# A change to a kernel

A Trainium2 kernel in Tile. Each change is traced through the code before it is run; then its result is given, and at the end why.

## The inputs

From the reference program:

~~~python
D_MODEL = 1024
BATCH = 1
SEQ = 256
DEPTH = 2
MIX_WIDTH = D_MODEL
GM_HEADS = 4
GM_WIDTH = MIX_WIDTH // 2
GM_HEAD_DIM = GM_WIDTH // GM_HEADS
GM_CHUNK = 128
GLA_HEADS = 4
GLA_WIDTH = MIX_WIDTH - GM_WIDTH
GLA_DV = GLA_WIDTH // GLA_HEADS
GLA_KEY_WIDTH = GLA_WIDTH // 2
GLA_DK = GLA_KEY_WIDTH // GLA_HEADS
GLA_GATE_RANK = 16
GLA_TAU = 16.0
GLA_CHUNK = 64
IN_COLS = 2 * GM_WIDTH + 2 * GLA_KEY_WIDTH + 2 * GLA_WIDTH + GLA_GATE_RANK
D_FF = 2816
N_EXPERTS = 8
TOP_K = 2
D_FF_EXPERT = 3584
N_DENSE = (DEPTH + 1) // 2
N_MOE = DEPTH // 2
LN_EPS = 1e-5
RMS_EPS = 1e-6
DEEPNORM_ALPHA = (2 * DEPTH) ** 0.25
DEEPNORM_BETA = (8 * DEPTH) ** -0.25
kernel_name = 'hybrid_gmlp_gla_deepnorm_moe'
_drawn_inputs = setup_inputs
def setup_inputs(seed: int = 0) -> dict:
    key = jax.random.key(seed)
    ks = jax.random.split(key, 22)
    nrm = jax.random.normal
    f32 = jnp.float32
    D = D_MODEL
    return {
        'x': nrm(ks[0], (BATCH, SEQ, D), f32),
        'w_in': nrm(ks[1], (DEPTH, D, IN_COLS), f32) * D ** -0.5,
        'gm_ws': nrm(ks[2], (DEPTH, GM_HEADS, GM_CHUNK, GM_CHUNK), f32) * GM_CHUNK ** -0.5,
        'gm_bs': 1.0 + 0.1 * nrm(ks[3], (DEPTH, GM_HEADS, GM_CHUNK), f32),
        'gm_ln_g': 1.0 + 0.1 * nrm(ks[4], (DEPTH, GM_WIDTH), f32),
        'gm_ln_b': 0.02 * nrm(ks[5], (DEPTH, GM_WIDTH), f32),
        'gla_wa2': nrm(ks[6], (DEPTH, GLA_GATE_RANK, GLA_KEY_WIDTH), f32) * GLA_GATE_RANK ** -0.5,
        'gla_ba': 0.1 * nrm(ks[7], (DEPTH, GLA_KEY_WIDTH), f32),
        'gla_norm_g': 1.0 + 0.1 * nrm(ks[8], (DEPTH, GLA_WIDTH), f32),
        'w_out': nrm(ks[9], (DEPTH, MIX_WIDTH, D), f32) * MIX_WIDTH ** -0.5 * DEEPNORM_BETA,
        'ln_mix_g': 1.0 + 0.1 * nrm(ks[10], (DEPTH, D), f32),
        'ln_mix_b': 0.02 * nrm(ks[11], (DEPTH, D), f32),
        'ffn_w_gate': nrm(ks[12], (N_DENSE, D, D_FF), f32) * D ** -0.5,
        'ffn_w_up': nrm(ks[13], (N_DENSE, D, D_FF), f32) * D ** -0.5,
        'ffn_w_down': nrm(ks[14], (N_DENSE, D_FF, D), f32) * D_FF ** -0.5 * DEEPNORM_BETA,
        'router_w': nrm(ks[15], (N_MOE, D, N_EXPERTS), f32) * D ** -0.5,
        'exp_w_gate': nrm(ks[16], (N_MOE, N_EXPERTS, D, D_FF_EXPERT), f32) * D ** -0.5,
        'exp_w_up': nrm(ks[17], (N_MOE, N_EXPERTS, D, D_FF_EXPERT), f32) * D ** -0.5,
        'exp_w_down': nrm(ks[18], (N_MOE, N_EXPERTS, D_FF_EXPERT, D), f32) * D_FF_EXPERT ** -0.5 * DEEPNORM_BETA,
        'ln_ffn_g': 1.0 + 0.1 * nrm(ks[19], (DEPTH, D), f32),
        'ln_ffn_b': 0.02 * nrm(ks[20], (DEPTH, D), f32),
    }
def setup_inputs(seed=0):
    import zlib
    import numpy as np
    out = dict(_drawn_inputs(seed))
    spreads = {}
    factors = {'gm_ln_b': 8.0, 'gla_ba': 5.099}
    for name, (base, spread) in spreads.items():
        noise = np.random.default_rng([zlib.crc32(name.encode()), seed]).standard_normal(out[name].shape)
        drawn = base * np.exp(spread * noise) if base else spread * noise
        out[name] = __import__('jax').numpy.asarray(drawn.astype(out[name].dtype))
    for name, factor in factors.items():
        out[name] = (out[name] * factor).astype(out[name].dtype)
    return out
~~~

## The kernel

This version passes the check below.

~~~python
from contextlib import ExitStack
import concourse.bass as bass
import concourse.tile as tile
from concourse import mybir
from concourse.masks import make_identity
from concourse._compat import with_exitstack
F32 = mybir.dt.float32
F32R = mybir.dt.float32r
I32 = mybir.dt.int32
AF = mybir.ActivationFunctionType
ALU = mybir.AluOpType
AX = mybir.AxisListType
P = 128
D = 1024
KT = D // P
DEPTH = 2
H = 4
FF = 2816
FE = 3584
NE = 8
ALPHA = float((2 * DEPTH) ** 0.25)
LN_EPS = 1e-5
RMS_EPS = 1e-6
TAU = 16.0
NS = 15
NX = 2
NR = 6
NC = 3
NQ = 5
NB2 = 13
NB1 = 7
NBT = 15
LEAD = 18
LEAD_E = 8
@with_exitstack
def trunk(ctx: ExitStack, tc: tile.TileContext, x, w_in, gm_ws, gm_bs, gm_ln_g, gm_ln_b, gla_wa2, gla_ba,
          gla_norm_g, w_out, ln_mix_g, ln_mix_b, ffn_g, ffn_u, ffn_d, router_w, exp_g, exp_u, exp_d,
          ln_ffn_g, ln_ffn_b, out):
    nc = tc.nc
    x = x[0]
    out = out[0]
    const = ctx.enter_context(tc.tile_pool(name="const", bufs=1))
    wt = ctx.enter_context(tc.tile_pool(name="wt", bufs=1))
    act = ctx.enter_context(tc.tile_pool(name="act", bufs=2))
    mix_only = ctx.enter_context(ExitStack())
    mix = mix_only.enter_context(tc.tile_pool(name="mix", bufs=1))
    ps_y = ctx.enter_context(tc.tile_pool(name="psy", bufs=4, space=bass.MemoryType.PSUM))
    ps_w = ctx.enter_context(tc.tile_pool(name="psw", bufs=4, space=bass.MemoryType.PSUM))
    def f4(name, dt=F32, shape=(P, D)):
        return act.tile(list(shape), dt, tag="f4", name=name, bufs=2)
    def s2(name, dt=F32, shape=(P, 512)):
        return act.tile(list(shape), dt, tag="s2", name=name, bufs=NB2)
    def s1(name, dt=F32, shape=(P, 256)):
        return mix.tile(list(shape), dt, tag="s1", name=name, bufs=NB1)
    def tiny(name, n, dt=F32):
        return act.tile([P, n], dt, tag="tiny", name=name, bufs=NBT, padded_shape=[P, 32])
    def psy(name, shape=(P, 512), dt=F32):
        return ps_y.tile(list(shape), dt, tag="y", name=name)
    def psw(name, shape=(P, 512), dt=F32):
        return ps_w.tile(list(shape), dt, tag="w", name=name)
    ctx.enter_context(tc.manual_schedule())
    xf = [f4(f"xin{tb}") for tb in range(2)]
    nc.sync.dma_start(xf[0], x[0:P, :])
    warm = const.tile([P, 1], F32, name="warm")
    nc.vector.memset(warm, 0.0)
    nc.scalar.activation(warm, warm, AF.Gelu)
    ident = const.tile([P, P], F32, name="ident")
    make_identity(nc, ident)
    tri = s2("tri")[:, 0:P]
    nc.gpsimd.memset(tri, 1.0 / TAU)
    nc.gpsimd.affine_select(tri, tri, pattern=[[1, P]], compare_op=ALU.is_ge, fill=0.0, base=0,
                            channel_multiplier=-1)
    nc.gpsimd.memset(tri[0:64, 64:128], 0.0)
    suf = s2("suf")[:, 0:P]
    nc.gpsimd.memset(suf, 1.0 / TAU)
    nc.gpsimd.affine_select(suf, suf, pattern=[[-1, P]], compare_op=ALU.is_ge, fill=0.0, base=-1,
                            channel_multiplier=1)
    nc.gpsimd.memset(suf[64:128, 0:64], 0.0)
    cmask = const.tile([P, 2], F32, name="cmask")
    nc.gpsimd.memset(cmask, 0.0)
    nc.gpsimd.memset(cmask[0:64, 0:1], 1.0)
    nc.gpsimd.memset(cmask[64:128, 1:2], 1.0)
    tri_r = mix.tile([P, P], F32R, name="tri_r")
    nc.vector.tensor_copy(tri_r, tri)
    suf_r = mix.tile([P, P], F32R, name="suf_r")
    nc.vector.tensor_copy(suf_r, suf)
    cind_r = const.tile([P, 2], F32R, name="cind_r")
    nc.vector.tensor_scalar(cind_r, cmask, 1.0 / TAU, None, op0=ALU.mult)
    mask_i = tri_r.bitcast(I32)
    mhalf = const.tile([P, 4], F32, name="mhalf")
    nc.gpsimd.memset(mhalf, -0.5)
    qbd = []
    scT = []
    for tb in range(2):
        t = mix.tile([P, 2, 2, P], F32, name=f"qbd{tb}")
        nc.gpsimd.memset(t, 0.0)
        qbd.append(t)
        t = mix.tile([P, H, P], F32, name=f"scT{tb}")
        nc.gpsimd.memset(t, 0.0)
        scT.append(t)
    idle = list(range(NS))
    room = [wt] * NS
    class Stream:
        def __init__(self):
            self.plan, self.index, self.parts, self.raw, self.held = [], {}, {}, {}, {}
            self.loaded = self.split = self.freed = 0
            self.hold = False
            self.now = self.at = 0
            self.lead, self.reserve = LEAD, NR
        def add(self, key, src, a, b, pieces=1, ticks=4):
            self.index[key] = len(self.plan)
            self.plan.append((src, a, b, pieces, self.at))
            self.at += ticks
        def cols(self, key, w, c0, n, pieces=(1, 1), ticks=None):
            v = w[:, c0:c0 + n].rearrange("(k p) n -> p k n", p=P)
            kk = 2048 // n
            for u in range(KT // kk):
                self.add((*key, u), v[:, u * kk:u * kk + kk, :], kk, n, pieces[u], ticks or kk)
        def rows(self, key, w, r0, ticks=4):
            self.add(key, w[r0:r0 + 256, :].rearrange("(k p) n -> p k n", p=P), 2, D, 1, ticks)
        def slot(self, name, dt, a, b):
            n = idle.pop(0)
            t = room[n].tile([P, 2048], dt, tag=f"w{n}", name=name)
            return t[:, 0:a * b].rearrange("p (a b) -> p a b", a=a), n
        def load(self):
            i = self.loaded
            src, a, b, pieces, _ = self.plan[i]
            self.raw[i] = r, _ = self.slot(f"r{i}", F32, a, b)
            n = a // pieces
            for q in range(0, a, n):
                nc.sync.dma_start(r[:, q:q + n, :], src[:, q:q + n, :])
            self.loaded += 1
        def convert(self):
            for _ in self.converting():
                pass
        def converting(self):
            i = self.split
            src, a, b, pieces, _ = self.plan[i]
            if i == self.loaded:
                self.load()
            r, slot = self.raw.pop(i)
            h, sh = self.slot(f"h{i}", F32R, a, b)
            l, sl = self.slot(f"l{i}", F32R, a, b)
            n = a // pieces
            for q in range(0, a, n):
                split(h[:, q:q + n, :], l[:, q:q + n, :], r[:, q:q + n, :])
                yield
            idle.append(slot)
            self.parts[i] = h, l
            self.held[i] = sh, sl
            self.split += 1
        def pump(self, most=100, lead=None):
            lead = lead or self.lead
            while True:
                while self.loaded < len(self.plan) and (
                        len(idle) > 1 + max(0, self.freed + self.reserve - self.split)):
                    self.load()
                if not most or self.split == len(self.plan) or len(idle) < 2:
                    break
                if self.plan[self.split][4] > self.now + lead:
                    break
                self.convert()
                most -= 1
        def get(self, key):
            i = self.index[key]
            while self.split <= i:
                self.convert()
            return self.parts[i]
        def free(self, key):
            assert self.index[key] == self.freed, (key, self.index[key], self.freed)
            self.parts.pop(self.freed)
            idle.extend(self.held.pop(self.freed))
            self.freed += 1
    W = Stream()
    class Task:
        def __init__(self, gen):
            self.gen, self.wait, self.over = gen, 0, False
            side.append(self)
            self.step()
        def step(self):
            try:
                self.wait = next(self.gen)
            except StopIteration:
                self.over = True
        def finish(self):
            while not self.over:
                self.step()
    side = []
    def tick(n=1):
        for _ in range(n):
            for t in list(side):
                if not t.over:
                    t.wait -= 1
                    if t.wait <= 0:
                        t.step()
            side[:] = [t for t in side if not t.over]
            W.now += 1
            W.pump(0 if W.hold else 100)
    def mm3(ps, xh, xl, wh, wl, start, stop):
        nc.tensor.matmul(ps, xh, wh, start=start, stop=False)
        nc.tensor.matmul(ps, xh, wl, start=False, stop=False)
        nc.tensor.matmul(ps, xl, wh, start=False, stop=stop)
    def split(dst_h, dst_l, src):
        nc.scalar.activation(dst_h, src, AF.Copy)
        nc.vector.tensor_tensor(dst_l, src, dst_h.bitcast(F32), op=ALU.subtract)
    def bcast(v, n):
        return v.rearrange("(o n) -> o n", o=1).broadcast_to([P, n])
    def load_gb(g, b, nm):
        r = []
        for v, n in ((g, "g"), (b, "b")):
            r.append([])
            for hf in range(2):
                t = s2(f"{n}{nm}{hf}")
                nc.gpsimd.dma_start(t, bcast(v[hf * 512:hf * 512 + 512], 512))
                r[-1].append(t)
        return r
    def rsqrt(dst, src, eps, n):
        nc.vector.tensor_scalar(dst, src, eps, None, op0=ALU.add)
        nc.gpsimd.tensor_tensor(dst, dst, mhalf[:, 0:n], op=ALU.pow)
    def norm(y, st, gt, bt, nm):
        mv = tiny(f"mv{nm}", 2)
        nc.vector.bn_aggr(mv, st)
        rs = tiny(f"rs{nm}", 1)
        rsqrt(rs, mv[:, 1:2], LN_EPS, 1)
        for hf in range(2):
            s = slice(hf * 512, hf * 512 + 512)
            nc.vector.scalar_tensor_tensor(y[:, s], y[:, s], mv[:, 0:1], gt[hf], op0=ALU.subtract, op1=ALU.mult)
            nc.vector.scalar_tensor_tensor(y[:, s], y[:, s], rs, bt[hf], op0=ALU.mult, op1=ALU.add)
    def to_T(tb, nm, xT):
        xh = act.tile([P, KT, P], F32R, tag="xh", name=f"xh{nm}{tb}")
        xl = act.tile([P, KT, P], F32R, tag="xl", name=f"xl{nm}{tb}")
        xT[tb] = xh, xl
        for hf in range(2):
            tp = psw(f"tp{nm}{tb}{hf}", (P, 4, P))
            for j in range(4):
                c = (hf * 4 + j) * P
                nc.tensor.transpose(tp[:, j, :], xf[tb][:, c:c + P], ident)
            split(xh[:, hf * 4:hf * 4 + 4, :], xl[:, hf * 4:hf * 4 + 4, :], tp)
            if hf == 0:
                yield 2
    def ln_T(py, tb, gb, nm, xT, lag, release):
        W.hold = True
        st = tiny(f"st{nm}{tb}", 12)
        for hf in range(2):
            s = slice(hf * 512, hf * 512 + 512)
            nc.vector.scalar_tensor_tensor(xf[tb][:, s], xf[tb][:, s], ALPHA, py[tb][hf], op0=ALU.mult, op1=ALU.add)
            nc.vector.bn_stats(st[:, hf * 6:hf * 6 + 6], xf[tb][:, s])
        norm(xf[tb], st, *gb, f"{nm}{tb}")
        if tb == 1:
            W.pump(1, 100)
        yield lag
        yield from to_T(tb, nm, xT)
        if release:
            W.hold = False
            W.pump()
    def boundary(mm, py, gb, nm, xT, release=True):
        W.lead = 100
        mm(0)
        W.lead = LEAD
        t0 = Task(ln_T(py, 0, gb, nm, xT, 8, False))
        mm(1)
        t0.finish()
        return Task(ln_T(py, 1, gb, nm, xT, 10, release))
    def products(keys, xT, n, nm, done, ready=None, paired=False):
        if paired:
            for i, key in enumerate(keys):
                ps = [psw(f"{nm}{i}{tb}") for tb in range(2)]
                for u in range(2):
                    wh, wl = W.get((*key, u))
                    for tb in range(2):
                        xh, xl = xT[tb]
                        for j in range(4):
                            k = 4 * u + j
                            mm3(ps[tb], xh[:, k, :], xl[:, k, :], wh[:, j, :], wl[:, j, :], k == 0, k == KT - 1)
                            tick()
                        if u == 1:
                            done(i, tb, ps[tb])
                    W.free((*key, u))
            return
        for tb in range(2):
            if tb == 1 and ready is not None:
                ready.finish()
            for i, key in enumerate(keys):
                p = psw(f"{nm}{i}{tb}")
                kk = 2048 // n
                for u in range(KT // kk):
                    wh, wl = W.get((*key, u))
                    xh, xl = xT[tb]
                    for j in range(kk):
                        k = u * kk + j
                        mm3(p[:, 0:n], xh[:, k, :], xl[:, k, :], wh[:, j, :], wl[:, j, :], k == 0, k == KT - 1)
                        tick()
                    if tb == 1:
                        W.free((*key, u))
                done(i, tb, p)
    def transposed_parts(sg, nm, kt):
        tp = psw(f"th{nm}", (P, 4, P))
        for j in range(kt):
            nc.tensor.transpose(tp[:, j, :], sg[:, j * P:(j + 1) * P], ident)
        ch = act.tile([P, 4, P], F32R, tag="ch", name=f"ch{nm}", bufs=4)
        cl = act.tile([P, 4, P], F32R, tag="cl", name=f"cl{nm}", bufs=4)
        split(ch[:, 0:kt, :], cl[:, 0:kt, :], tp[:, 0:kt, :])
        return ch, cl
    def row_mm(py, key, ck, cl, first, last):
        wh, wl = W.get(key)
        for j in range(2):
            for hf in range(2):
                s = slice(hf * 512, hf * 512 + 512)
                mm3(py[hf], ck[:, j, :], cl[:, j, :], wh[:, j, s], wl[:, j, s], first and j == 0, last and j == 1)
            tick(2)
    wa_h, wa_l, wa2 = [], [], []
    stage = const.tile([P, P], F32, name="stage")
    nc.gpsimd.memset(stage, 0.0)
    cols = const.tile([P, H * DEPTH], F32, name="cols")
    def column_vectors():
        stp = psy("stp", (P, P))
        nc.tensor.transpose(stp, stage, ident)
        nc.vector.tensor_copy(cols, stp[:, 0:H * DEPTH])
    def bs_col(l, h):
        return cols[:, H * l + h:H * l + h + 1]
    def small_weights(l, queue, lag):
        t = s2(f"wa{l}", F32, (P, KT, 16))
        queue.dma_start(t, w_in[l, :, 2560:2576].rearrange("(k p) n -> p k n", p=P))
        t2 = mix.tile([17, 256], F32, tag="wa2", name=f"wa2_{l}")
        queue.dma_start(t2[0:16, :], gla_wa2[l])
        queue.dma_start(t2[16:17, :], gla_ba[l:l + 1, :])
        th = mix.tile([P, KT, 16], F32R, tag="wah", name=f"wah{l}")
        tl = mix.tile([P, KT, 16], F32R, tag="wal", name=f"wal{l}")
        yield lag
        split(th, tl, t)
        wa_h.append(th)
        wa_l.append(tl)
        wa2.append(t2)
    rw_h = const.tile([P, KT, NE], F32R, name="rw_h")
    rw_l = const.tile([P, KT, NE], F32R, name="rw_l")
    def router_weights():
        t = s2("rw", F32, (P, KT, NE))
        nc.gpsimd.dma_start(t, router_w[0].rearrange("(k p) n -> p k n", p=P))
        yield 40
        split(rw_h, rw_l, t)
    def mixer_plan(l):
        if l == 0:
            W.cols(("qk", l), w_in[l], 1024, 512, (4, 2), 8)
            W.cols(("v", l), w_in[l], 1536, 512, ticks=8)
        else:
            W.cols(("qk", l), w_in[l], 1024, 512)
            W.cols(("v", l), w_in[l], 1536, 512)
            W.at += 16
        W.cols(("gv", l), w_in[l], 512, 512)
        W.cols(("gu", l), w_in[l], 0, 512)
        W.at += 16
        W.cols(("og", l), w_in[l], 2048, 512)
        W.at += 8
        W.rows(("wo", l, 0), w_out[l], 0, 8)
        for u in range(1, 4):
            W.rows(("wo", l, u), w_out[l], u * 256)
        W.at += 12
    def mixer_small(l, queue):
        gmg = s2(f"gmg{l}")
        gmb = s2(f"gmb{l}")
        wsn = s2(f"wsn{l}", F32, (P, H, P))
        ngb = s2(f"ngb{l}")
        queue.dma_start(gmg, bcast(gm_ln_g[l], 512))
        queue.dma_start(gmb, bcast(gm_ln_b[l], 512))
        queue.dma_start(wsn, gm_ws[l].rearrange("h t s -> t h s"))
        queue.dma_start(ngb, bcast(gla_norm_g[l], 512))
        nc.gpsimd.affine_select(wsn, wsn, pattern=[[0, H], [-1, P]], compare_op=ALU.is_ge, fill=0.0, base=0,
                                channel_multiplier=1)
        return gmg, gmb, wsn, ngb
    def mixer(l, xT, small, ready, nxT):
        gmg, gmb, wsn, ngb = small
        wsT = s2(f"wsT{l}", F32, (P, H, P))
        pms = [None, None]
        cat = [[None, None], [None, None]]
        tasks = {}
        def gated(i, tb, p):
            if i == 0:
                tasks["gv", tb] = Task(gated_v(tb, p))
            else:
                tasks["gu", tb] = Task(gated_u(tb, p))
        def gated_v(tb, p):
            gv = s2(f"gv{l}{tb}")
            nc.scalar.activation(gv, p, AF.Gelu)
            st = tiny(f"gst{l}{tb}", 24)
            mv = tiny(f"gmv{l}{tb}", 8)
            rs = tiny(f"grs{l}{tb}", 4)
            for h in range(H):
                nc.vector.bn_stats(st[:, h * 6:h * 6 + 6], gv[:, h * P:(h + 1) * P])
            for h in range(H):
                nc.vector.bn_aggr(mv[:, 2 * h:2 * h + 2], st[:, h * 6:h * 6 + 6])
            rsqrt(rs, mv.rearrange("p (h t) -> p h t", t=2)[:, :, 1], LN_EPS, 4)
            for h in range(H):
                s = slice(h * P, (h + 1) * P)
                nc.vector.scalar_tensor_tensor(gv[:, s], gv[:, s], mv[:, 2 * h:2 * h + 1], gmg[:, s],
                                               op0=ALU.subtract, op1=ALU.mult)
            for h in range(H):
                s = slice(h * P, (h + 1) * P)
                nc.vector.scalar_tensor_tensor(gv[:, s], gv[:, s], rs[:, h:h + 1], gmb[:, s],
                                               op0=ALU.mult, op1=ALU.add)
            if tb == 0:
                yield 4
                if l == 0:
                    column_vectors()
                tp = psy(f"wst{l}", (P, H, P))
                for h in range(H):
                    nc.tensor.transpose(tp[:, h, :], wsn[:, h, :], ident)
                nc.scalar.activation(wsT, tp, AF.Copy)
                yield 8
            else:
                yield 12
            pm = psy(f"pm{l}{tb}", (P, H, P))
            for h in range(H):
                nc.tensor.matmul(pm[:, h, :], wsT[:, h, :], gv[:, h * P:(h + 1) * P], start=True, stop=True)
            pms[tb] = pm
        def gated_u(tb, p):
            gu = s2(f"gu{l}{tb}")
            nc.scalar.activation(gu, p, AF.Gelu)
            yield 5
            tasks["gv", tb].finish()
            for h in range(H):
                s = slice(h * P, (h + 1) * P)
                nc.vector.scalar_tensor_tensor(gu[:, s], pms[tb][:, h, :], bs_col(l, h), gu[:, s],
                                               op0=ALU.add, op1=ALU.mult)
            yield 4
            cat[tb][0] = transposed_parts(gu, f"a{l}{tb}", 4)
        pqk = [None, None]
        vs = [None, None]
        ons = [None, None]
        def attend(i, tb, p):
            if i == 0:
                pqk[tb] = p
            else:
                vs[tb] = s2(f"v{l}{tb}")
                nc.scalar.activation(vs[tb], p, AF.Copy)
        def attention():
            yield 5 if l else 14
            z = psy(f"z{l}", (P, 2, 256))
            for tb in range(2):
                if tb == 1:
                    yield 6
                    if ready is not None:
                        ready.finish()
                xh, xl = xT[tb]
                pa = psy(f"pa{l}{tb}", (16, P))
                for k in range(KT):
                    mm3(pa, wa_h[l][:, k, :], wa_l[l][:, k, :], xh[:, k, :], xl[:, k, :], k == 0, k == KT - 1)
                aT = s1(f"aT{l}{tb}", F32, (17, P))
                nc.gpsimd.memset(aT, 1.0)
                nc.vector.tensor_copy(aT[0:16, :], pa)
                yield 5
                nc.tensor.matmul(z[:, tb, :], aT, wa2[l], start=True, stop=True)
            e = s2(f"e{l}", F32, (P, 2, 256))
            la = s2(f"la{l}", F32, (P, 2, 256))
            lh = s2(f"lh{l}", F32R, (P, 2, 256))
            ll = s2(f"ll{l}", F32R, (P, 2, 256))
            nc.scalar.activation(e, z, AF.Abs)
            nc.scalar.activation(e, e, AF.Exp, scale=-1.0)
            nc.scalar.activation(e, e, AF.Ln, bias=1.0)
            nc.vector.scalar_tensor_tensor(la, z, 0.0, e, op0=ALU.min, op1=ALU.subtract)
            split(lh, ll, la)
            yield 12
            pd = psy(f"pd{l}", (P, 2, 4))
            ebss, einvs = [], []
            for tb in range(2):
                pb = psy(f"pb{l}{tb}")
                for i, m in enumerate((tri_r, suf_r)):
                    o = pb[:, i * 256:i * 256 + 256]
                    nc.tensor.matmul(o, m, lh[:, tb, :], start=True, stop=False)
                    nc.tensor.matmul(o, m, ll[:, tb, :], start=False, stop=True)
                for p in range(2):
                    o = pd[:, tb, p * 2:p * 2 + 2]
                    nc.tensor.matmul(o, lh[:, tb, p * P:p * P + P], cind_r, start=True, stop=False)
                    nc.tensor.matmul(o, ll[:, tb, p * P:p * P + P], cind_r, start=False, stop=True)
                ebs = s2(f"ebs{l}{tb}")
                nc.scalar.activation(ebs, pb, AF.Exp)
                einv = s1(f"einv{l}{tb}")
                nc.scalar.activation(einv, pb[:, 0:256], AF.Exp, scale=-1.0)
                ebss.append(ebs)
                einvs.append(einv)
            dec = tiny(f"dec{l}", 8)
            nc.scalar.activation(dec, pd.rearrange("p a b -> p (a b)"), AF.Exp)
            yield 3
            qks, kdms, kTs = [], [], []
            for tb in range(2):
                ebs = ebss[tb]
                qk = s2(f"qkd{l}{tb}")
                nc.vector.scalar_tensor_tensor(qk[:, 0:256], pqk[tb][:, 0:256], 0.125, ebs[:, 0:256],
                                               op0=ALU.mult, op1=ALU.mult)
                nc.vector.tensor_tensor(qk[:, 256:512], pqk[tb][:, 256:512], einvs[tb], op=ALU.mult)
                kdm = s2(f"kdm{l}{tb}", F32, (P, 2, 256))
                for c in range(2):
                    if tb == 1 and c == 1:
                        continue
                    nc.vector.scalar_tensor_tensor(kdm[:, c, :], pqk[tb][:, 256:512], cmask[:, c:c + 1],
                                                   ebs[:, 256:512], op0=ALU.mult, op1=ALU.mult)
                qks.append(qk)
                kdms.append(kdm)
            for tb in range(2):
                yield 4
                pt = psy(f"qkT{l}{tb}")
                for j in range(4):
                    nc.tensor.transpose(pt[:, j * P:(j + 1) * P], qks[tb][:, j * P:(j + 1) * P], ident)
                kT = s1(f"kT{l}{tb}", F32, (P, 2, P))
                nc.scalar.activation(kT.rearrange("p a b -> p (a b)"), pt[:, 256:512], AF.Copy)
                for hh in range(2):
                    r = slice(64 * hh, 64 * hh + 64)
                    nc.scalar.activation(qbd[tb][r, :, hh, :], pt[r, 0:256].rearrange("p (a b) -> p a b", a=2),
                                         AF.Copy)
                kTs.append(kT)
            S = [None] * 4
            for c in range(3):
                tb = c // 2
                pk = psy(f"kv{l}{c}", (P, 2, 256))
                for p in range(2):
                    nc.tensor.matmul(pk[:, p, :], kdms[tb][:, c % 2, p * P:p * P + P],
                                     vs[tb][:, p * 256:p * 256 + 256], start=True, stop=True)
                s = s1(f"S{l}{c}", F32, (P, 2, P))
                for hh in range(2):
                    r = slice(64 * hh, 64 * hh + 64)
                    if c == 0:
                        nc.vector.tensor_copy(s[r], pk[r, :, hh * P:hh * P + P])
                    else:
                        for p in range(2):
                            d = tb * 4 + p * 2 + c % 2
                            nc.vector.scalar_tensor_tensor(s[r, p, :], S[c][r, p, :], dec[r, d:d + 1],
                                                           pk[r, p, hh * P:hh * P + P], op0=ALU.mult, op1=ALU.add)
                S[c + 1] = s
                yield 2
            for tb in range(2):
                psc = psy(f"sc{l}{tb}", (P, H, P))
                for p in range(2):
                    nc.tensor.matmul(psc[:, 2 * p:2 * p + 2, :], kTs[tb][:, p, :], qbd[tb][:, p, :, :],
                                     start=True, stop=True)
                nc.vector.copy_predicated(scT[tb], mask_i.unsqueeze(1).to_broadcast([P, H, P]), psc)
            for tb in range(2):
                yield 3
                po = psy(f"o{l}{tb}", (P, H, P))
                for h in range(H):
                    p, hh = divmod(h, 2)
                    for c in (2 * tb, 2 * tb + 1):
                        r = slice(64 * (c % 2), 64 * (c % 2) + 64)
                        nc.tensor.matmul(po[r, h, :], scT[tb][:, h, r], vs[tb][:, h * P:(h + 1) * P], start=True,
                                         stop=c == 0)
                        if c > 0:
                            nc.tensor.matmul(po[r, h, :], qbd[tb][:, p, hh, r], S[c][:, p, :], start=False, stop=True)
                sq = s2(f"sq{l}{tb}", F32, (P, H, P))
                nc.scalar.activation(sq, po, AF.Square)
                ms = tiny(f"ms{l}{tb}", 4)
                nc.vector.tensor_reduce(ms, sq, axis=AX.X, op=ALU.add)
                nc.vector.tensor_scalar(ms, ms, 1.0 / P, RMS_EPS, op0=ALU.mult, op1=ALU.add)
                nc.gpsimd.tensor_tensor(ms, ms, mhalf, op=ALU.pow)
                on = s2(f"on{l}{tb}", F32, (P, H, P))
                for h in range(H):
                    nc.vector.scalar_tensor_tensor(on[:, h, :], po[:, h, :], ms[:, h:h + 1],
                                                   ngb[:, h * P:(h + 1) * P], op0=ALU.mult, op1=ALU.mult)
                ons[tb] = on
        def out_gate(i, tb, p):
            tasks["og", tb] = Task(gate_o(tb, p))
        def gate_o(tb, p):
            sg = s2(f"sg{l}{tb}")
            nc.scalar.activation(sg, p, AF.Silu)
            tasks["att"].finish()
            nc.vector.tensor_tensor(sg, ons[tb].rearrange("p a b -> p (a b)"), sg, op=ALU.mult)
            yield 3
            cat[tb][1] = transposed_parts(sg, f"b{l}{tb}", 4)
        tasks["att"] = Task(attention())
        products([("qk", l), ("v", l)], xT, 512, f"qv{l}", attend, ready, l == 0)
        products([("gv", l), ("gu", l)], xT, 512, f"gm{l}", gated)
        products([("og", l)], xT, 512, f"og{l}", out_gate)
        if l == DEPTH - 1:
            mix_only.close()
            more = ctx.enter_context(tc.tile_pool(name="more", bufs=1))
            room.extend([more] * NX)
            idle.extend(range(NS, NS + NX))
        gb = load_gb(ln_mix_g[l], ln_mix_b[l], f"mix{l}")
        py = [[psy(f"wo{l}{tb}{hf}") for hf in range(2)] for tb in range(2)]
        def out_mm(u, tb):
            tasks["gu", tb].finish()
            if u >= 2:
                tasks["og", tb].finish()
            ch, cl = cat[tb][u // 2]
            s = slice(2 * (u % 2), 2 * (u % 2) + 2)
            row_mm(py[tb], ("wo", l, u), ch[:, s, :], cl[:, s, :], u == 0, u == 3)
            if tb == 1:
                W.free(("wo", l, u))
        out_mm(0, 0)
        out_mm(0, 1)
        return boundary(lambda tb: [out_mm(u, tb) for u in (1, 2, 3)], py, gb, f"m{l}", nxT,
                        l + 1 < DEPTH)
    def hidden(pg, pu, nm, n):
        sg = s2(f"sg{nm}")
        nc.scalar.activation(sg[:, 0:n], pg[:, 0:n], AF.Silu)
        nc.vector.tensor_tensor(sg[:, 0:n], pu[:, 0:n], sg[:, 0:n], op=ALU.mult)
        return sg
    GROUPS = [(c, min(512, FF - c)) for c in range(0, FF, 512)]
    def ffn_plan():
        for g, (c0, n) in enumerate(GROUPS):
            W.cols(("fg", g), ffn_g[0], c0, n)
            W.cols(("fu", g), ffn_u[0], c0, n)
            W.at += 16
            if 0 < g < len(GROUPS) - 1:
                for u in range(2):
                    W.rows(("fd", 2 * g - 2 + u), ffn_d[0], ((g - 1) * 2 + u) * 256, 8)
        for u in range(FF // 256 - 3, FF // 256):
            W.rows(("fd", u), ffn_d[0], u * 256)
        W.at += 12
    def ffn(xT, ready, nxT, between):
        nu = FF // 256
        py = [[psy(f"fy{tb}{hf}") for hf in range(2)] for tb in range(2)]
        hT = {}
        def down(u, tb):
            if (u // 2, tb, 0) in hT:
                hT[u // 2, tb, 0].finish()
            ch, cl = hT[u // 2, tb]
            s = slice(2 * (u % 2), 2 * (u % 2) + 2)
            row_mm(py[tb], ("fd", u), ch[:, s, :], cl[:, s, :], u == 0, u == nu - 1)
            if tb == 1:
                W.free(("fd", u))
        for g, (c0, n) in enumerate(GROUPS):
            pgs = {}
            def finish(tb, pu, g=g, n=n):
                sg = hidden(pgs[tb], pu, f"f{g}{tb}", n)
                yield 4
                hT[g, tb] = transposed_parts(sg, f"f{g}{tb}", n // P)
            def done(i, tb, p):
                if i == 0:
                    pgs[tb] = p
                else:
                    hT[g, tb, 0] = Task(finish(tb, p))
            products([("fg", g), ("fu", g)], xT, n, f"f{g}", done, ready if g == 0 else None)
            if g in between:
                between[g]()
            if 0 < g < len(GROUPS) - 1:
                for u in (2 * g - 2, 2 * g - 1):
                    for tb in range(2):
                        down(u, tb)
        gb = load_gb(ln_ffn_g[0], ln_ffn_b[0], "ffn0")
        return boundary(lambda tb: [down(u, tb) for u in range(nu - 3, nu)], py, gb, "f", nxT)
    NG = FE // 512
    def moe_plan():
        for e in range(NE):
            for g in range(NG):
                W.cols(("eg", e, g), exp_g[0, e], g * 512, 512)
                W.cols(("eu", e, g), exp_u[0, e], g * 512, 512)
                if e + g == 0:
                    W.at += 16
                if e + g:
                    pe, pg = (e, g - 1) if g else (e - 1, NG - 1)
                    for u in range(2):
                        W.rows(("ed", pe, pg, u), exp_d[0, pe], (pg * 2 + u) * 256)
        for u in range(2):
            W.rows(("ed", NE - 1, NG - 1, u), exp_d[0, NE - 1], ((NG - 1) * 2 + u) * 256)
    def moe_constants():
        iota = const.tile([P, P], F32, name="iota")
        nc.gpsimd.iota(iota, pattern=[[1, P]], base=0, channel_multiplier=0, allow_small_or_imprecise_dtypes=True)
        pri = const.tile([P, NE], F32, name="pri")
        nc.gpsimd.iota(pri, pattern=[[-1, NE]], base=NE, channel_multiplier=0, allow_small_or_imprecise_dtypes=True)
        ut = const.tile([P, P], F32, name="ut")
        nc.gpsimd.memset(ut, 1.0)
        nc.gpsimd.affine_select(ut, ut, pattern=[[1, P]], compare_op=ALU.is_ge, fill=0.0, base=-1,
                                channel_multiplier=-1)
        ones = const.tile([P, P], F32, name="ones")
        nc.gpsimd.memset(ones, 1.0)
        ecst = const.tile([P, 2], F32, name="ecst")
        nc.gpsimd.memset(ecst, 2.718281828459045)
        return iota, pri, ut, ones, ecst
    def moe(xT, ready, consts):
        iota, pri, ut, ones, ecst = consts
        lg = const.tile([P, 2, NE], F32, name="lg")
        plt = psy("plt", (P, 2, NE))
        lTs = []
        def logits(tb):
            xh, xl = xT[tb]
            pl = psy(f"lg{tb}", (NE, P))
            for k in range(KT):
                mm3(pl, rw_h[:, k, :], rw_l[:, k, :], xh[:, k, :], xl[:, k, :], k == 0, k == KT - 1)
            lT = s2(f"lT{tb}", F32, (NE, P))
            nc.scalar.activation(lT, pl, AF.Copy)
            lTs.append(lT)
        def bc(t):
            return t.to_broadcast([P, 2, NE])
        pri_b = pri.unsqueeze(1).to_broadcast([P, 2, NE])
        def first_max(src, nm):
            m = const.tile([P, 2, 1], F32, name=f"m{nm}")
            nc.vector.tensor_reduce(m, src, axis=AX.X, op=ALU.max)
            q = const.tile([P, 2, NE], F32, name=f"q{nm}")
            nc.vector.tensor_tensor(q, src, bc(m), op=ALU.is_equal)
            nc.vector.tensor_tensor(q, q, pri_b, op=ALU.mult)
            r = const.tile([P, 2, 1], F32, name=f"r{nm}")
            nc.vector.tensor_reduce(r, q, axis=AX.X, op=ALU.max)
            nc.vector.tensor_tensor(q, q, bc(r), op=ALU.is_equal)
            return m, q
        sel = const.tile([P, 2, NE], F32, name="sel")
        rk = const.tile([P, 2, NE], F32, name="rk")
        gates = const.tile([P, 2, NE], F32, name="gates")
        cnt_i = const.tile([P, 1], I32, name="cnt_i")
        x2 = [[None, None], [None, None]]
        def parts_of_x(tb):
            for part in range(2):
                x2[tb][part] = [s2(f"x2{part}{tb}{hf}", F32R) for hf in range(2)]
            for hf in range(2):
                split(x2[tb][0][hf], x2[tb][1][hf], xf[tb][:, hf * 512:hf * 512 + 512])
        def routing():
            yield 2
            logits(0)
            yield 14
            ready.finish()
            parts_of_x(0)
            logits(1)
            parts_of_x(1)
            yield 2
            for tb in range(2):
                nc.tensor.transpose(plt[:, tb, :], lTs[tb], ident[0:NE, 0:NE])
            nc.vector.tensor_copy(lg, plt)
            m1, oh1 = first_max(lg, "1")
            lg2 = const.tile([P, 2, NE], F32, name="lg2")
            nc.vector.scalar_tensor_tensor(lg2, oh1, -3.0e38, lg, op0=ALU.mult, op1=ALU.add)
            m2, oh2 = first_max(lg2, "2")
            nc.vector.tensor_tensor(sel, oh1, oh2, op=ALU.add)
            W.pump(1, 100)
            yield 6
            pr = psy("pr", (P, 2, NE))
            nc.tensor.matmul(pr[:, 0, :], ut, sel[:, 0, :], start=True, stop=True)
            nc.tensor.matmul(pr[:, 1, :], ut, sel[:, 1, :], start=True, stop=False)
            nc.tensor.matmul(pr[:, 1, :], ones, sel[:, 0, :], start=False, stop=True)
            pc = psy("pc", (P, NE))
            for tb in range(2):
                nc.tensor.matmul(pc, ones, sel[:, tb, :], start=tb == 0, stop=tb == 1)
            nc.vector.scalar_tensor_tensor(rk, pr, 1.0, sel, op0=ALU.add, op1=ALU.mult)
            nc.vector.tensor_scalar(rk, rk, -1.0, None, op0=ALU.add)
            experts[0].one_hot()
            W.pump(1, 100)
            yield 3
            yield from experts[0].gather()
            W.hold = False
            yield 60
            cnt = const.tile([P, 1], F32, name="cnt")
            nc.vector.tensor_reduce(cnt, pc, axis=AX.X, op=ALU.max)
            nc.vector.tensor_copy(cnt_i, cnt)
            w12 = const.tile([P, 2, 2], F32, name="w12")
            dl = const.tile([P, 2], F32, name="dl")
            nc.vector.tensor_tensor(dl, m2[:, :, 0], m1[:, :, 0], op=ALU.subtract)
            nc.gpsimd.tensor_tensor(dl, ecst, dl, op=ALU.pow)
            nc.vector.tensor_scalar(w12[:, 0, :], dl, 1.0, None, op0=ALU.add)
            nc.vector.reciprocal(w12[:, 0, :], w12[:, 0, :])
            nc.vector.tensor_tensor(w12[:, 1, :], dl, w12[:, 0, :], op=ALU.mult)
            for tb in range(2):
                nc.vector.tensor_scalar(gates[:, tb, :], oh1[:, tb, :], w12[:, 0, tb:tb + 1], None, op0=ALU.mult)
                nc.vector.scalar_tensor_tensor(gates[:, tb, :], oh2[:, tb, :], w12[:, 1, tb:tb + 1], gates[:, tb, :],
                                               op0=ALU.mult, op1=ALU.add)
                nc.vector.tensor_scalar(xf[tb], xf[tb], ALPHA, None, op0=ALU.mult)
        class Expert:
            def __init__(self, nm, rank, gate):
                self.nm, self.rank, self.gate = nm, rank, gate
                self.hT = {}
            def one_hot(self):
                nm = self.nm
                self.oh = act.tile([P, 2, P], F32R, tag="oh", name=f"oh{nm}")
                for tb in range(2):
                    nc.vector.tensor_scalar(self.oh[:, tb, :], iota, self.rank(tb), None, op0=ALU.is_equal)
            def pick(self, p, src):
                for j in range(4):
                    n = 0
                    for tb in range(2):
                        for part in range(2):
                            nc.tensor.matmul(p[:, j, :], src(tb, part, j), self.oh[:, tb, :], start=n == 0,
                                             stop=n == 3)
                            n += 1
            def gather_from_scratch(self):
                self.one_hot()
                yield 4
                yield from self.gather()
            def gather(self):
                nm = self.nm
                tp = psw(f"oht{nm}", (P, 2, P))
                for tb in range(2):
                    nc.tensor.transpose(tp[:, tb, :], self.oh[:, tb, :].bitcast(F32), ident)
                self.pt = act.tile([P, 2, P], F32R, tag="pt", name=f"pt{nm}")
                nc.scalar.activation(self.pt, tp, AF.Copy)
                xh = act.tile([P, KT, P], F32R, tag="xh", name=f"exh{nm}")
                xl = act.tile([P, KT, P], F32R, tag="xl", name=f"exl{nm}")
                self.x = xh, xl
                for hf in range(2):
                    p = psw(f"gx{nm}{hf}", (P, 4, P))
                    self.pick(p, lambda tb, part, j: x2[tb][part][hf][:, j * P:(j + 1) * P])
                    split(xh[:, hf * 4:hf * 4 + 4, :], xl[:, hf * 4:hf * 4 + 4, :], p)
                    if hf == 0:
                        yield 2
            def product(self, units, nm):
                xh, xl = self.x
                p = psw(nm)
                for u, ((wh, wl), free) in enumerate(units):
                    for j in range(4):
                        k = 4 * u + j
                        mm3(p, xh[:, k, :], xl[:, k, :], wh[:, j, :], wl[:, j, :], k == 0, k == KT - 1)
                        tick()
                    free()
                return p
            def finish(self, g, pg, pu):
                sg = hidden(pg, pu, f"e{self.nm}{g}", 512)
                yield 13
                self.hT[g] = transposed_parts(sg, f"e{self.nm}{g}", 4)
            def down(self, g, units):
                if g == 0:
                    self.y = [psy(f"ey{self.nm}{hf}") for hf in range(2)]
                ch, cl = self.hT[g]
                for u, ((wh, wl), free) in enumerate(units):
                    for j in range(2):
                        k = 2 * u + j
                        for hf in range(2):
                            s = slice(hf * 512, hf * 512 + 512)
                            mm3(self.y[hf], ch[:, k, :], cl[:, k, :], wh[:, j, s], wl[:, j, s],
                                g == 0 and k == 0, g == NG - 1 and k == 3)
                        tick(2)
                    free()
            def scatter(self):
                yp = []
                for hf in range(2):
                    yh = act.tile([P, 512], F32R, tag="ch", name=f"yh{self.nm}{hf}", bufs=4)
                    yl = act.tile([P, 512], F32R, tag="cl", name=f"yl{self.nm}{hf}", bufs=4)
                    split(yh, yl, self.y[hf])
                    yp.append((yh, yl))
                yield 3
                for hf in range(2):
                    yh, yl = yp[hf]
                    s = slice(hf * 512, hf * 512 + 512)
                    for tb in range(2):
                        p = psw(f"sc{self.nm}{hf}{tb}")
                        nc.tensor.matmul(p, self.pt[:, tb, :], yh, start=True, stop=False)
                        nc.tensor.matmul(p, self.pt[:, tb, :], yl, start=False, stop=True)
                        nc.vector.scalar_tensor_tensor(xf[tb][:, s], p, self.gate(tb), xf[tb][:, s],
                                                       op0=ALU.mult, op1=ALU.add)
                    yield 2
        def stream(keys):
            for key in keys:
                yield W.get(key), lambda: W.free(key)
        experts = [Expert(str(e), lambda tb, e=e: rk[:, tb, e:e + 1], lambda tb, e=e: gates[:, tb, e:e + 1])
                   for e in range(NE)]
        pgs = {}
        first = [None, None]
        tasks = {}
        def first_done(i, tb, p):
            if i == 0:
                pgs[tb] = p
                return
            sg = hidden(pgs[tb], p, f"e0_{tb}", 512)
            first[tb] = s2(f"sh{tb}", F32R), s2(f"sl{tb}", F32R)
            split(*first[tb], sg)
        W.reserve = NQ
        tasks["route"] = Task(routing())
        products([("eg", 0, 0), ("eu", 0, 0)], xT, 512, "e0", first_done, ready)
        while W.hold:
            tasks["route"].step()
        W.lead, W.reserve = LEAD_E, NC
        def first_hidden():
            yield 4
            p = psw("gh", (P, 4, P))
            experts[0].pick(p, lambda tb, part, j: first[tb][part][:, j * P:(j + 1) * P])
            ch = act.tile([P, 4, P], F32R, tag="ch", name="che0f", bufs=4)
            cl = act.tile([P, 4, P], F32R, tag="cl", name="cle0f", bufs=4)
            split(ch, cl, p)
            experts[0].hT[0] = ch, cl
        prev = (experts[0], 0)
        hidden_tasks = {}
        for e, ex in enumerate(experts):
            for g in range(NG):
                if (e, g) == (0, 0):
                    continue
                if g == 0:
                    tasks["gather", e].finish()
                pg = ex.product(stream([("eg", e, g, u) for u in range(2)]), f"eg{e}{g}")
                if (e, g) == (0, 1):
                    hidden_tasks[0, 0] = Task(first_hidden())
                pu = ex.product(stream([("eu", e, g, u) for u in range(2)]), f"eu{e}{g}")
                task = Task(ex.finish(g, pg, pu))
                px, pgr = prev
                if (int(px.nm), pgr) in hidden_tasks:
                    hidden_tasks[int(px.nm), pgr].finish()
                px.down(pgr, stream([("ed", int(px.nm), pgr, u) for u in range(2)]))
                if pgr == NG - 1:
                    Task(px.scatter())
                prev = (ex, g)
                hidden_tasks[e, g] = task
                if g == NG - 3 and e + 1 < NE:
                    tasks["gather", e + 1] = Task(experts[e + 1].gather_from_scratch())
        px, pgr = prev
        hidden_tasks[NE - 1, NG - 1].finish()
        px.down(pgr, stream([("ed", int(px.nm), pgr, u) for u in range(2)]))
        Task(px.scatter()).finish()
        most = nc.values_load(cnt_i[0:1, 0:1], min_val=0, max_val=2 * P)
        with tc.If(most > P):
            num = const.tile([P, 1], F32, name="num")
            nc.vector.memset(num, 0.0)
            eid = const.tile([P, NE], F32, name="eid")
            nc.vector.tensor_scalar(eid, pri, -1.0, float(NE), op0=ALU.mult, op1=ALU.add)
            with tc.For_i(0, NE) as ei:
                mine = tiny("mine", NE)
                nc.vector.tensor_scalar(mine, eid, num, None, op0=ALU.is_equal)
                rg = tiny("rg", 4)
                for i, t in enumerate((rk, gates)):
                    for tb in range(2):
                        pick = tiny(f"pick{i}{tb}", NE)
                        nc.vector.tensor_tensor(pick, t[:, tb, :], mine, op=ALU.mult)
                        nc.vector.tensor_reduce(rg[:, i * 2 + tb:i * 2 + tb + 1], pick, axis=AX.X, op=ALU.add)
                nc.vector.tensor_scalar(rg[:, 0:2], rg[:, 0:2], float(-P), None, op0=ALU.add)
                nc.vector.tensor_scalar(num, num, 1.0, None, op0=ALU.add)
                def w(t):
                    return t[0, bass.ds(ei, 1)].rearrange("o a b -> (o a) b")
                def units(plan):
                    own = Stream()
                    plan(own)
                    for key in list(own.index):
                        yield own.get(key), lambda: own.free(key)
                def cols_of(t, g):
                    return units(lambda o: o.cols((), w(t), g * 512, 512))
                def rows_of(g):
                    return units(lambda o: [o.rows((u,), w(exp_d), (g * 2 + u) * 256) for u in range(2)])
                ex = Expert("z", lambda tb: rg[:, tb:tb + 1], lambda tb: rg[:, 2 + tb:3 + tb])
                Task(ex.gather_from_scratch()).finish()
                for g in range(NG):
                    pg = ex.product(cols_of(exp_g, g), f"egz{g}")
                    pu = ex.product(cols_of(exp_u, g), f"euz{g}")
                    Task(ex.finish(g, pg, pu)).finish()
                    ex.down(g, rows_of(g))
                Task(ex.scatter()).finish()
    mixer_plan(0)
    ffn_plan()
    mixer_plan(1)
    moe_plan()
    W.load()
    nc.sync.dma_start(xf[1], x[P:2 * P, :])
    W.load()
    wa = small_weights(0, nc.sync, 0)
    next(wa)
    W.load()
    for l in range(DEPTH):
        nc.sync.dma_start(stage[H * l:H * l + H, :], gm_bs[l])
    small = mixer_small(0, nc.sync)
    pre = psy("pre", (P, P))
    for _ in range(14):
        nc.tensor.transpose(pre, ident, ident)
    xT = [None, None]
    u0 = W.converting()
    next(u0)
    for _ in to_T(0, "in", xT):
        pass
    for _ in u0:
        pass
    for _ in to_T(1, "in", xT):
        pass
    W.convert()
    W.convert()
    for _ in wa:
        pass
    W.pump()
    nxT = [None, None]
    ready = mixer(0, xT, small, None, nxT)
    xT, nxT = nxT, [None, None]
    def small_of_1():
        small.append(mixer_small(1, nc.gpsimd))
    small = []
    ready = ffn(xT, ready, nxT, {0: lambda: Task(small_weights(1, nc.gpsimd, 40)), 1: lambda: Task(router_weights()),
                                 2: small_of_1})
    xT, nxT = nxT, [None, None]
    ready = mixer(1, xT, small[0], ready, nxT)
    consts = moe_constants()
    moe(nxT, ready, consts)
    gb = load_gb(ln_ffn_g[1], ln_ffn_b[1], "ffn1")
    for tb in range(2):
        st = tiny(f"stz{tb}", 12)
        for hf in range(2):
            nc.vector.bn_stats(st[:, hf * 6:hf * 6 + 6], xf[tb][:, hf * 512:hf * 512 + 512])
        norm(xf[tb], st, *gb, f"z{tb}")
        for hf in range(2):
            s = slice(hf * 512, hf * 512 + 512)
            nc.sync.dma_start(out[tb * P:(tb + 1) * P, s], xf[tb][:, s])
_INS = ['x', 'w_in', 'gm_ws', 'gm_bs', 'gm_ln_g', 'gm_ln_b', 'gla_wa2', 'gla_ba', 'gla_norm_g', 'w_out',
        'ln_mix_g', 'ln_mix_b', 'ffn_w_gate', 'ffn_w_up', 'ffn_w_down', 'router_w', 'exp_w_gate', 'exp_w_up',
        'exp_w_down', 'ln_ffn_g', 'ln_ffn_b']
def kernel(**inputs):
    import numpy as np
    import concourse.bacc as bacc
    from concourse.bass_utils import run_bass_kernel_spmd
    nc = bacc.Bacc("TRN2", target_bir_lowering=False, num_devices=1, dynamic_dma_scratch_size=4096)
    arrays, args = {}, []
    for name in _INS:
        a = np.ascontiguousarray(inputs[name])
        arrays[f"in_{name}"] = a
        args.append(nc.dram_tensor(f"in_{name}", a.shape, mybir.dt.from_np(a.dtype), kind="ExternalInput").ap())
    args.append(nc.dram_tensor("out_0", (1, 256, D), F32, kind="ExternalOutput").ap())
    with tile.TileContext(nc) as tc:
        trunk(tc, *args)
    r = run_bass_kernel_spmd(nc, [arrays], core_ids=[0])
    return r.results[0]["out_0"]
~~~

## The check

Each version is built for the chip and then run in the instruction-level simulator with its race detector on. The run must end, and the outputs must be finite and agree with the reference within bounds. A version can fail by a data race, a semaphore race, a deadlock, NaN or inf, wrong values, a read of memory that it has not written, or a refusal by the build. The simulator fills memory that was never written with NaN and refuses most reads of bytes that still belong to an earlier tile. Tile gives a tile its slot at its first write; tiles of one tag take their slots in the order in which the code first writes them, while other ready work may be reordered; a deadlock over slots is found when the kernel is built.

## Change 1, to the kernel above

~~~diff
--- before.py
+++ after.py
@@ -22,12 +22,12 @@
 LN_EPS = 1e-5
 RMS_EPS = 1e-6
 TAU = 16.0
-NS = 15
+NS = 16
 NX = 2
 NR = 6
 NC = 3
 NQ = 5
-NB2 = 13
+NB2 = 12
 NB1 = 7
 NBT = 15
 LEAD = 18
@@ -450,14 +450,13 @@
                 yield 5
                 nc.tensor.matmul(z[:, tb, :], aT, wa2[l], start=True, stop=True)
             e = s2(f"e{l}", F32, (P, 2, 256))
-            la = s2(f"la{l}", F32, (P, 2, 256))
             lh = s2(f"lh{l}", F32R, (P, 2, 256))
             ll = s2(f"ll{l}", F32R, (P, 2, 256))
             nc.scalar.activation(e, z, AF.Abs)
             nc.scalar.activation(e, e, AF.Exp, scale=-1.0)
             nc.scalar.activation(e, e, AF.Ln, bias=1.0)
-            nc.vector.scalar_tensor_tensor(la, z, 0.0, e, op0=ALU.min, op1=ALU.subtract)
-            split(lh, ll, la)
+            nc.vector.scalar_tensor_tensor(e, z, 0.0, e, op0=ALU.min, op1=ALU.subtract)
+            split(lh, ll, e)
             yield 12
             pd = psy(f"pd{l}", (P, 2, 4))
             ebss, einvs = [], []
@@ -483,17 +482,16 @@
             qks, kdms, kTs = [], [], []
             for tb in range(2):
                 ebs = ebss[tb]
-                qk = s2(f"qkd{l}{tb}")
-                nc.vector.scalar_tensor_tensor(qk[:, 0:256], pqk[tb][:, 0:256], 0.125, ebs[:, 0:256],
+                nc.vector.scalar_tensor_tensor(ebs[:, 0:256], pqk[tb][:, 0:256], 0.125, ebs[:, 0:256],
                                                op0=ALU.mult, op1=ALU.mult)
-                nc.vector.tensor_tensor(qk[:, 256:512], pqk[tb][:, 256:512], einvs[tb], op=ALU.mult)
                 kdm = s2(f"kdm{l}{tb}", F32, (P, 2, 256))
                 for c in range(2):
                     if tb == 1 and c == 1:
                         continue
                     nc.vector.scalar_tensor_tensor(kdm[:, c, :], pqk[tb][:, 256:512], cmask[:, c:c + 1],
                                                    ebs[:, 256:512], op0=ALU.mult, op1=ALU.mult)
-                qks.append(qk)
+                nc.vector.tensor_tensor(ebs[:, 256:512], pqk[tb][:, 256:512], einvs[tb], op=ALU.mult)
+                qks.append(ebs)
                 kdms.append(kdm)
             for tb in range(2):
                 yield 4
@@ -549,7 +547,7 @@
                 nc.vector.tensor_reduce(ms, sq, axis=AX.X, op=ALU.add)
                 nc.vector.tensor_scalar(ms, ms, 1.0 / P, RMS_EPS, op0=ALU.mult, op1=ALU.add)
                 nc.gpsimd.tensor_tensor(ms, ms, mhalf, op=ALU.pow)
-                on = s2(f"on{l}{tb}", F32, (P, H, P))
+                on = sq
                 for h in range(H):
                     nc.vector.scalar_tensor_tensor(on[:, h, :], po[:, h, :], ms[:, h:h + 1],
                                                    ngb[:, h * P:(h + 1) * P], op0=ALU.mult, op1=ALU.mult)
@@ -844,7 +842,7 @@
                 pgs[tb] = p
                 return
             sg = hidden(pgs[tb], p, f"e0_{tb}", 512)
-            first[tb] = s2(f"sh{tb}", F32R), s2(f"sl{tb}", F32R)
+            first[tb] = [act.tile([P, 512], F32R, tag=t, name=f"{t}e{tb}", bufs=4) for t in ("ch", "cl")]
             split(*first[tb], sg)
         W.reserve = NQ
         tasks["route"] = Task(routing())
~~~

### Trace

1. The diff, hunk by hunk.
 - `NS` 15→16: tags `w0`..`w15` in `wt`, 8192 bytes each; the later `more` slots become numbers 16 and 17.
 - `NB2` 13→12: `s2` slots, 2048 bytes each.
 - `attention()`: `la` goes; its value is written over `e`, and `split(lh, ll, e)` reads it.
 - `qk` goes; the scaled q and k are written into the halves of `ebs`, the k half after the `kdm` writes.
 - `on = sq`: the normed output overwrites the squares.
 - `first[tb]` moves from two `s2` tiles to tags `ch` and `cl`, 4 slots each.

2. Space in bytes per partition.
 - `wt`: 16×8192 = 131072.
 - `act`: f4 8192, s2 12×2048 = 24576, tiny 15×128 = 1920, xh 8192, xl 8192, ch 8192, cl 8192, oh 2048, pt 2048; sum 71552.
 - `mix`: s1 7168, tri_r and suf_r 1024, two `qbd` 4096, two `scT` 4096, wa2 1024, wah and wal 1024; sum 18432.
 - `const`: ident, stage, iota, ut, ones 2560; rw_h and rw_l 512; seven 64-byte tiles 448; three 32-byte tiles 96; w12 and mhalf 32; eight 8-byte tiles 64; four 4-byte tiles 16; sum 3728, or 4064 if each small tile is rounded to 32.
 - Total: 224784, or 225120 rounded.
 - The Trainium skill's SBUF page gives 224 KiB active less the descriptor scratch. The code sets `dynamic_dma_scratch_size=4096`, which leaves about 225280.
 - It fits, by at most a few hundred bytes. With 13 s2 slots it would not. `more` takes 16384 in place of the closed 18432.

3. Slot indices. `room` has 16 entries, then is extended by `[more] * NX`, and `idle` gains 16 and 17. Both lists agree.

4. Can the stream pop from an empty `idle`? `load` through `pump` needs `len(idle) > 1 + max(0, freed + reserve - split)`. With s = split−freed, idle stays at least 1+R−s: a conversion takes one net slot and lowers the bound by one; a free gives two and raises it by one. Early on, three loads leave 13 and the first conversion leaves 12. In a middle trip `products` holds four units, so the fourth `get` sees s=3, R=6, idle ≥ 4, enough for three pops. At the first expert R=5 gives idle ≥ 3, still enough for a load plus two. Later R=3 with units freed one by one. The bound never uses NS. Further loading ahead only waits for releases already written earlier in the code.

5. Are 12 `s2` slots enough in mixer 0? Ticks: paired qk 1–16, v 17–32, gv0 to 40, gu0 to 48, gv1 to 56, gu1 to 64. Attention steps at 14, 19, 25, 30, 42, 45, 49, 53.
 - Before the mixer: gmg, gmb, wsn, ngb = 4; `wa0` is gone after its split.
 - Tick 28: v0 → 5. Tick 30: e, lh, ll → 8, then e ends → 7. Tick 32: v1 → 8. Tick 40: gv0 → 9.
 - Tick 42: ebs0 → 10; lh and ll end with the second `pd` matmuls; ebs1 → 9.
 - Tick 44: wsT → 10, wsn ends → 9. Tick 45: kdm0, kdm1 → 11.
 - After tick 48: gu0 → 12: gmg, gmb, ngb, v0, v1, gv0, wsT, ebs0, ebs1, kdm0, kdm1, gu0.
 - Tick 49: transposing `qks[0]` ends ebs0 → 11. Tick 52 ends gv0; 53 ends ebs1; 55 and 57 end the kdm tiles before much is added.
 Exactly full, never over.

6. Mixer 1 is unpaired: v0 at 16, e/lh/ll at 21, v1 at 32, ebs at 33, kdm at 36, giving 4+2+2+2 = 10. At 40 ebs0 ends as gv0 arrives. At the FFN end, the four small tiles, four of `load_gb` and up to two `sg` make 10. These close.

7. MoE. `x2` holds 8 for the whole phase. At tick 16 routing writes them with lT0 and lT1, making 10; then `hidden` for tb=0 adds `sg`, 11. Had sh0 and sl0 remained in s2, this point would reach 13. The mix1 gains are already spent, because `norm` runs when its task is created. Experts add one or two `sg`: at most 10. The final `load_gb` comes after the last read of `x2`.

8. Can `ch`/`cl` overflow instead? The mixer's four `cat` pairs end with the last `out_mm`, before `moe`. Then first[0] and first[1] make 2. `first_hidden` picks from both and only then writes `che0f`, so 3 at most even if releases lag. The part for (0,1) comes after that. The new tiles are `[P, 512]` F32R, 2048 bytes, the same as `[P, 4, P]`; `scatter` already uses that shape. `split(*first[tb], sg)` unpacks a list of two, h then l, and `src(tb, part, j)` keeps that order. Writer precedes reader, both operands F32R.

9. Is `e` safe in place? `scalar_tensor_tensor(e, z, 0.0, e, ...)` reads each element at the address it then writes, with the same shape. The skill's overlap warning for VectorE concerns partial overlaps and two-port modes; this has identical addresses and a PSUM input. The value min(z,0)−ln(1+exp(−|z|)) is unchanged.

10. Does `kdm` see the decay factors? `kdm` reads `ebs[:, 256:512]` for c=0 and 1 (c=0 alone for tb=1); only afterwards does `tensor_tensor(ebs[:, 256:512], ...)` overwrite. The q half is read only by its own in-place write. `einvs` comes from `pb`, not `ebs`. The transposes read columns j*128 of the same layout as `qk` had. RAW and WAR waits on these tiles are generated from the accesses.

11. `on = sq`: `tensor_reduce(ms, sq)` precedes the writes, and those go through `ms`, which passes GpSimd after the reduce. The writes read `po`, not `sq`. `sq0` stays live until `gate_o`, taking one slot where two were taken.

12. Forecast. No fault is found; values should be identical to the earlier kernel. The riskiest new access is the overwrite of `ebs[:, 256:512]`, closed by its place after the `kdm` loop. The thin margins are the 12-of-12 s2 count after tick 48 and at most a few hundred bytes of SBUF; both close on the printed lines, and an unseen reservation is the remaining doubt.

Verdict before the run: it passes the check (chance of passing: 86 in 100).

### Result

The version passed the check.

## Why change 1 passed

A near version deadlocked:

~~~text
DeadlockException: Deadlock detected!
Tile sl1_3495 (needed by I-3497, InstTensorTensor from kernel.py::205) is waiting for a slot of tag 's2' of pool 'act' (bufs=12); all of that tag's slots are held by sge0_1_3491, sh0_3336, sh1_3494, sl0_3337, x2000_3290, x2001_3291, x2010_3325, x2011_3326, x2100_3292, x2101_3293, x2110_3327, x2111_3328.
Tile r81_3574 (needed by I-3575, InstDMACopy from kernel.py::131) is waiting for a slot of tag 'w9' of pool 'wt' (bufs=1); all of that tag's slots are held by r69_3120.
If the tiles on a line above must be live at the same time, raise bufs= for their tag or give some of them another tag.
  line 989, in kernel: with tile.TileContext(nc) as tc:
~~~

From that version to this one:

~~~diff
--- before.py
+++ after.py
@@ -843,5 +843,5 @@
                 return
             sg = hidden(pgs[tb], p, f"e0_{tb}", 512)
-            first[tb] = s2(f"sh{tb}", F32R), s2(f"sl{tb}", F32R)
+            first[tb] = [act.tile([P, 512], F32R, tag=t, name=f"{t}e{tb}", bufs=4) for t in ("ch", "cl")]
             split(*first[tb], sg)
         W.reserve = NQ
~~~

The place that decides is the start of `moe`. The eight `x2` tiles hold `s2` slots through every expert's `gather`, that of expert `z` in the `For_i` loop included. While `first_done` runs for tb=1, only `sg` is added to them. The line that keeps this right is `first[tb] = [act.tile([P, 512], F32R, tag=t, ...) for t in ("ch", "cl")]`: the kept parts take two slots in each four-slot tag, and `che0f`/`cle0f` a third.

The near version kept `s2(f"sh{tb}", F32R), s2(f"sl{tb}", F32R)`. Its message lists 8 `x2` tiles, sh0, sl0, sge0_1 and sh1 in all 12 slots, while sl1 needs a thirteenth. None can leave. `sge0_1` is still an input of the subtract that writes sl1. `pick` reads tb=0 and tb=1 for each j, so sh0 and sl0 have reads left at j=3, behind reads of sl1. The `x2` tiles await later experts. The `w9` line, waiting on r69, is likely a consequence: conversions queue behind that subtract.

The rule comes from the message: tiles live together must fit in their tag's `bufs`. With `NB2 = 12` the old placement needs 13. The in-place uses of `e`, `ebs` and `sq` each write after the last read of the old value, or in the instruction that makes that read at the same addresses.

The trace in hindsight. The forecast was right. Steps 7 and 8 decided it: the first counts the `s2` pressure in `moe`, the second the room in `ch`/`cl`.

Step 7 is false in "At tick 16 routing writes them with lT0 and lT1": `logits(0)` writes lT0 at tick 2; only lT1 and the eight `x2` tiles come at 16. Its 13 at tb=0 is right in code order, but the near run gave sl0 a slot, likely because the transposes of lT0 and lT1 went ahead. The fatal 13 is at tb=1: 8 + sh0, sl0, sge0_1, sh1, sl1.

The 224784 to 225120 bytes against about 225280 recount correctly, as does 12 of 12 after tick 48. The pass settles both doubts for the build; the chip was not run.

To carry over. When a tag's `bufs` is cut and tiles are moved to other tags, count the live tiles of both tags at the last tile of each group that one later reader consumes together. A tile whose reader can run ahead may leave, but one read only after the waiting tile is written cannot.
